# A change to a kernel

A Trainium2 kernel in raw Bass. Each change is traced through the code before it is run; then its result is given, and at the end why.

## The inputs

From the reference program:

~~~python
D_MODEL = 1024
BATCH = 1
SEQ = 256
DEPTH = 2
CTX_LEN = 256
GRID_W = 64
EPS = 1e-6
BR_WIDTH = D_MODEL // 2
N_BRANCH = 3
DA_SUB = 64
DA_VDIM = 2 * DA_SUB
DA_HEADS = BR_WIDTH // DA_VDIM
DA_QK = DA_HEADS * 2 * DA_SUB
BLOCK_Q = 128
ROPE_BASE = 10000.0
ROPE_NF = DA_SUB // 4
HY_WIDTH = BR_WIDTH
HY_SHORT = 3
HY_BANDS = 16
HY_EMB = 1 + 2 * HY_BANDS
HY_HIDDEN = 64
HY_TARGET = 1e-2
HY_FAST_DECAY = 0.3
HY_SLOW_DECAY = 1.5
HY_MIN_DECAY = math.log(HY_TARGET) / HY_SLOW_DECAY
HY_MAX_DECAY = math.log(HY_TARGET) / HY_FAST_DECAY
GM_WIDTH = BR_WIDTH
GM_GROUPS = 8
GM_CHUNK = 128
COL_K = 0
COL_V = COL_K + DA_QK
COL_Q = COL_V + BR_WIDTH
COL_GA = COL_Q + DA_QK
COL_HY = COL_GA + BR_WIDTH
COL_GB = COL_HY + 3 * HY_WIDTH
COL_GM = COL_GB + BR_WIDTH
COL_GC = COL_GM + 2 * GM_WIDTH
COL_MG = COL_GC + BR_WIDTH
COL_END = COL_MG + N_BRANCH * D_MODEL
N_HEADS = 16
HEAD_DIM = 64
ATTN_DIM = N_HEADS * HEAD_DIM
ROT_DIM = HEAD_DIM // 4
ROPE_THETA = 500000.0
D_FF = 2816
def setup_inputs(seed=0):
    out = dict(first_inputs(seed))
    for name, value in second_inputs(seed + 1).items():
        if name != "x":
            out[name + "_2"] = value
    return out
def setup_inputs(seed=0):
    import zlib
    import numpy as np
    out = dict(_drawn_inputs(seed))
    spreads = {}
    factors = {'da_lambda': 5.81,
     'da_subln': 4.72,
     'hy_short_b': 3.471,
     'gm_ln_g': 8.0,
     'gm_ln_b': 8.0,
     'gm_bs': 2.708,
     'ffn1_norm_2': 5.003,
     'mix_norm_2': 7.568,
     'ffn2_norm_2': 5.536,
     'kv_norm_2': 8.0,
     'final_norm_2': 2.722}
    for name, (base, spread) in spreads.items():
        noise = np.random.default_rng([zlib.crc32(name.encode()), seed]).standard_normal(out[name].shape)
        drawn = base * np.exp(spread * noise) if base else spread * noise
        out[name] = __import__('jax').numpy.asarray(drawn.astype(out[name].dtype))
    for name, factor in factors.items():
        out[name] = (out[name] * factor).astype(out[name].dtype)
    return out
~~~

## The kernel

This version passes the check below. Parts that the changes do not touch are left out, as marked.

~~~python
import math
from contextlib import ExitStack
import concourse.bass as bass
import numpy as np
from concourse import mybir
F32 = mybir.dt.float32
F32R = mybir.dt.float32r
ALU = mybir.AluOpType
ACT = mybir.ActivationFunctionType
AX_X = mybir.AxisListType.X
P = 128
T = 256
TT = T // P
D = 1024
KD = D // P
# ... lines 16 to 19 left out
FPAIRS = FF // (2 * P)
HEADS_A, SUB = 4, 64
HEADS_B, HD = 16, 64
SLOT = 1024
RING = 3
SEG = 3 * P
# ... lines 26 to 39 left out
FFN_SLOTS = 3 * FF // P
SCORES, TURN, HEADS_OUT, MISC = 2, 4, 5, 7
# ... lines 42 to 55 left out
    out, at = {}, 0
# ... lines 57 to 60 left out
def build(nc, weights, x_in, ctx_in, cols_in, consts_in, filter_consts_in, layer_in, filter_in, lam_in, out):
# ... lines 62 to 82 left out
    dram = dram_pass[1] + PASS_SLOTS
# ... lines 84 to 90 stand in the diff
        dram += n
# ... lines 92 to 98 left out
    with ctx:
        def sb(name, shape, dt=F32):
            return ctx.enter_context(nc.sbuf_tensor(name, shape, dt))
        def sem(name):
            return ctx.enter_context(nc.semaphore(name))
        PS = ctx.enter_context(nc.psum_tensor("PS", [P, 8, 512], F32))
# ... lines 105 to 108 left out
        cx = sb("cx", [P, KD, T])
        h_hi = sb("h_hi", [P, KD, T], F32R)
# ... lines 111 to 118 stand in the diff
        consts = sb("consts", [P, nconsts])
        layer = sb("layer", [P, nlayer])
# ... lines 121 to 124 left out
        zeros = sb("zeros", [P, P], mybir.dt.bfloat16)
# ... lines 126 to 132 left out
        stat = sb("stat", [P, 88])
        arena = sb("arena", [P, 10752])
        def col(name, j=0, n=1):
            a = col_at[name][0] + j
            return cols[:, a:a + n]
        def const(name):
            a, b = const_at[name]
            return consts[:, a:b]
# ... lines 141 to 143 left out
        def scratch(a, n, **kw):
            return arena[:, a:a + n]
# ... lines 146 to 149 left out
        rstd = scratch(10496, 256)
# ... lines 151 to 154 left out
        rope_raw = scratch(0, 1024).rearrange("p (b n) -> p b n", b=2)
# ... lines 156 to 188 left out
        ada_raw = [raw[:, 0, :], raw[:, 1, :], raw[:, 2, :], scratch(8192, SLOT)]
# ... lines 190 to 195 stand in the diff
        probs2 = scratch(3584, 4 * SEG).rearrange("p (b h n) -> p b h n", b=2, h=2)
        probs2_t = scratch(5120, 4 * SEG).rearrange("p (b h n) -> p b h n", b=2, h=2)
# ... lines 198 to 213 left out
        ln_rs = stat[:, 70:72]
        dots = stat[:, 72:74]
# ... lines 216 to 221 stand in the diff
        subln_g = by_layer[:, :, 1:2]
# ... lines 223 to 227 left out
        w_used = sem("w_used")
# ... lines 229 to 235 left out
        dve_chain = sem("dve_chain")
# ... lines 237 to 253 left out
        src_ready = sem("src_ready")
        sq_ready = sem("sq_ready")
        ms_ready = sem("ms_ready")
        rt_ready = sem("rt_ready")
        norm_v = sem("norm_v")
        norm_hi = sem("norm_hi")
        norm_lo = sem("norm_lo")
# ... lines 261 to 263 left out
        rope_in = sem("rope_in")
        rope_rot = sem("rope_rot")
        rope_out = sem("rope_out")
# ... lines 267 to 290 left out
        sel_ready = sem("sel_ready")
# ... lines 292 to 297 stand in the diff
        act_ready = sem("act_ready")
        sc2_done = sem("sc2_done")
        nm2_ready = sem("nm2_ready")
        biased_ready = sem("biased_ready")
# ... lines 302 to 308 left out
        qkv_evac = sem("qkv_evac")
# ... lines 310 to 313 left out
        def at(value, i, per):
            return value if i is None else i * per + value
        def f32(ap):
            return ap.bitcast(F32)
# ... lines 318 to 326 left out
        def taken(p, j):
            if ON_CTX[p]:
                return dve_evac, TAKEN_BASE[p] + j + 1
            if j < 4:
                return rope_in, ROPE_BASE[p] + j + 1
            return dve_evac, TAKEN_BASE[p] + j - 4 + 1
# ... lines 333 to 339 stand in the diff
            return sq_behind if nid in (0, 1) else sq
# ... lines 341 to 401 left out
        def _(pe):
# ... lines 403 to 408 left out
            def project(c, dst, i=None, per=0, tiles=None, hi=h_hi, lo=h_lo, nk=KD):
                slot_ready(c, i, per)
                r = c % RING
                for kk in range(nk):
                    if tiles is not None:
                        pe.wait_ge(*tiles(kk))
# ... lines 415 to 417 left out
                mm.then_inc(w_used, 1)
# ... lines 419 to 425 stand in the diff
                    for t in range(TT):
# ... lines 427 to 432 stand in the diff
            def norm(nid):
                bank = NORM_BANK(nid)
                for c in range(4):
                    pe.wait_ge(sq_ready, 4 * MS_ORDER.index(nid) + c + 1)
                    for kk in (2 * c, 2 * c + 1):
                        mm = pe.matmul(PS[:, bank, 0:T], ones[:, :], squares_of(nid)[:, kk, :], start=(kk == 0),
                                       stop=(kk == KD - 1))
                mm.then_inc(ms_ready, 1)
            def normed_tiles(nid_lo):
                return lambda kk: (norm_lo, KD * nid_lo + kk + 1)
# ... lines 443 to 518 left out
            def rotate(n, perm):
                pe.wait_ge(rope_in, n + 1)
                if n >= 1:
                    pe.wait_ge(rope_out, n)
                pe.matmul(PS[:, MISC, :], const(perm), rope_raw[:, n % 2, :], start=True,
                          stop=True).then_inc(rope_rot, 1)
# ... lines 525 to 662 left out
            def branch_sum(p, j):
                if j >= 2:
                    pe.wait_ge(src_ready, 4 * OUT_EVENT[p] + j - 1)
                pair(start[f"pass{p}_wo"] + 2 * j, 4 + j % 2,
                     tiles=(lambda kk: (m_lo, KD * p + kk + 1)) if j == 0 else None)
# ... lines 668 to 674 left out
            def down(c, s, f, i, per, last):
                slot_ready(c, i, per)
                r = c % RING
                for o in range(KD):
                    w = slice(o * P, o * P + P)
# ... lines 680 to 690 stand in the diff
                    pair(c + 2, 2 * s + 1, i, 12)
                def downs(c, s, i, base, last=False):
                    pe.wait_ge(act_ready, base if i is None else i * 2 + base)
# ... lines 694 to 700 stand in the diff
                        gate_up(c, (1 + e) % 2, i, g + 2 + e)
                        downs(c + 4, e % 2, i, a_ + 1 + e)
                for pr in (9, 10):
                    c = c0 + 4 + 6 * (pr - 1)
                    gate_up(c, pr % 2, None, g + pr + 1)
# ... lines 706 to 718 stand in the diff
                if unit >= 1 or n >= 1:
# ... lines 720 to 725 left out
            def values2(n, unit):
# ... lines 727 to 729 left out
                for h in range(2):
                    o, c = HD * h, unit * P + HD * h
                    pe.matmul(PS[o:o + HD, 6, 0:T], v2[:, 0, c:c + HD], probs2_t[:, unit % 2, h, 0:T],
                              start=True, stop=False)
# ... lines 734 to 763 stand in the diff
                    if j >= 2:
                        pe.wait_ge(src_ready, 4 * event + j - 1)
                    pair(c0 + 2 * j, 4 + j % 2, hi=g_hi, lo=g_lo,
                         tiles=(lambda kk: (o2_ready, 8 * n + kk + 1)) if j == 0 else None)
# ... lines 768 to 805 left out
            run_pass(2)
# ... lines 807 to 836 stand in the diff
            chain = [0]
            def link(ins):
                chain[0] += 1
                ins.then_inc(act_chain, 1)
                act.wait_ge(act_chain, chain[0])
# ... lines 842 to 853 left out
            def splits(c, n=2):
                for j in range(n):
                    split(c + j + RING)
# ... lines 857 to 864 left out
            def root(nid):
                act.wait_ge(ms_ready, MS_ORDER.index(nid) + 1)
                nc.scalar.activation(rt, PS[:, NORM_BANK(nid), 0:T], ACT.Sqrt, bias=eps[:, 0:1]).then_inc(rt_ready, 1)
            def norm(nid, src, event=None):
                squares(nid, src, event)
                root(nid)
            def high(nid_lo, shift=None, hi=h_hi):
                for kk in range(KD):
                    act.wait_ge(norm_v, KD * nid_lo + kk + 1)
                    if shift is None:
                        ins = nc.scalar.activation(hi[:, kk, :], normed_of(nid_lo)[:, kk, :], ACT.Copy)
                    else:
                        ins = nc.scalar.activation(hi[:, kk, :], normed_of(nid_lo)[:, kk, :], ACT.Identity, bias=shift(kk))
                    ins.then_inc(norm_hi, 1)
# ... lines 879 to 931 left out
            def run_pass(p):
# ... lines 933 to 973 left out
                each, per, ahead = (5, MERGE_TURN, 2) if p == 1 else (3, 9, 0)
                with act.Fori(0, 4) as i:
                    for b in range(3):
# ... lines 977 to 980 left out
                        act.wait_ge(w_used, i * per + (c + 3))
# ... lines 982 to 984 left out
                act.wait_ge(w_used, start[f"pass{p}_wo"])
                for kk in range(KD):
                    nc.scalar.activation(h_hi[:, kk, :], merged[:, kk, :], ACT.Copy).then_inc(m_hi, 1)
                act.wait_ge(m_lo, KD * (p + 1))
# ... lines 989 to 1013 stand in the diff
                b = unit % 2
                act.wait_ge(nm2_ready, 8 * n + unit + 1)
                for h in range(2):
                    m = 4 * b + h
                    nc.scalar.activation(probs2[:, b, h, 0:P], biased[:, b, h, 0:P], ACT.Exp,
                                         bias=neg_max[:, m:m + 1], accum_out=den[:, m:m + 1])
                    ins = nc.scalar.activation(probs2[:, b, h, P:SEG], biased[:, b, h, P:SEG], ACT.Exp,
                                               bias=neg_max[:, m + 2:m + 3], accum_out=den[:, m + 2:m + 3])
                ins.then_inc(p2_ready, 1)
            def take_turned2(n, unit):
                act.wait_ge(turned2, 8 * n + unit + 1)
                nc.scalar.activation(probs2_t[:, unit % 2, :, :], PS[:, TURN:TURN + 2, 0:SEG], ACT.Copy).then_inc(p2t_ready, 1)
# ... lines 1026 to 1038 stand in the diff
            sines(0)
            sines(1)
# ... lines 1041 to 1071 left out
            high(3, lambda kk: mod[:, 1, kk, 0:1])
            keys_queries(2)
# ... lines 1074 to 1103 stand in the diff
        def _(dve):
            V = nc.vector
            chain = [0]
            def link(ins):
                chain[0] += 1
                ins.then_inc(dve_chain, 1)
                dve.wait_ge(dve_chain, chain[0])
            def split(c, i=None, per=0):
                if i is None and c >= TOTAL:
                    return
                r = c % RING
                dve.wait_ge(w_hi_ready, c + 1 if i is None else i * per + (c + 1))
                V.tensor_tensor(w_lo[:, r, :], raw[:, r, :], f32(w_hi[:, r, :]), ALU.subtract).then_inc(w_lo_ready, 1)
            def splits(c, n=2):
                for j in range(n):
                    split(c + j + RING)
            def norm_rstd(nid):
                dve.wait_ge(rt_ready, MS_ORDER.index(nid) + 1)
                link(V.reciprocal(rstd, rt))
            def norm_split(nid, nid_lo, src, g, shift=None, hi=h_hi, lo=h_lo):
# ... lines 1124 to 1127 left out
                def low(kk):
                    dve.wait_ge(norm_hi, KD * nid_lo + kk + 1)
                    if shift is None:
                        ins = V.tensor_tensor(lo[:, kk, :], normed_of(nid_lo)[:, kk, :], f32(hi[:, kk, :]), ALU.subtract)
                    else:
                        ins = V.scalar_tensor_tensor(lo[:, kk, :], normed_of(nid_lo)[:, kk, :], shift(kk), f32(hi[:, kk, :]),
                                                     ALU.add, ALU.subtract)
                    ins.then_inc(norm_lo, 1)
                scale_(0)
                scale_(1)
                for kk in range(KD):
# ... lines 1139 to 1145 stand in the diff
                for kk in range(KD):
# ... lines 1147 to 1155 stand in the diff
                else:
                    dve.wait_ge(w_used, at(c + 2, i, MERGE_TURN))
                if m == 0 and turn > 0:
                    dve.wait_ge(ada_turned, at(turn, i, 1))
                n = 2 if i is None else 4
                V.tensor_copy(ada_rows[0:n, m * T:(m + 1) * T], PS[0:n, banks[m % 2], 0:T]).then_inc(ada_rows_ready, 1)
            def ada_take(turn, bank, i=None):
                dve.wait_ge(ada_turned, at(turn + 1, i, 1))
                dst = mod_raw[:, 12 * turn:12 * turn + 12] if i is None else mod_raw[:, bass.ds(i * 12, 12)]
                V.tensor_copy(dst, PS[:, bank, 0:12]).then_inc(ada_taken, 1)
# ... lines 1166 to 1168 left out
            def mod_vectors(l):
                dve.wait_ge(ada_taken, ADA_TURNS * (l + 1))
                m = mod_raw[:, :].rearrange("p (f w) -> p f w", w=2)
                for w in range(2):
                    ins = V.tensor_tensor(mod[:, l, :, w], m[:, :, w], col(f"ada_b{l}", 0, 24), ALU.add)
                link(ins)
                for w in range(2):
                    V.scalar_tensor_tensor(gain[:, l, :, w], mod[:, l, KD:2 * KD, w], 1.0, col(f"norm_pre{l}", 0, KD),
                                           ALU.add, ALU.mult)
                    ins = V.tensor_tensor(gate[:, l, :, w], mod[:, l, 2 * KD:3 * KD, w], col(f"norm_post{l}", 0, KD),
# ... lines 1179 to 1218 left out
                def two(t):
                    return const(t).rearrange("p (o t) -> p o t", o=1).to_broadcast([P, 2, T])
# ... lines 1221 to 1227 left out
            def take_values(c, bank, dst, done):
                dve.wait_ge(w_used, c + 2)
                V.tensor_copy(dst, PS[:, bank, :].rearrange("p (t c) -> p t c", t=TT)).then_inc(done, 1)
# ... lines 1231 to 1296 left out
            def run_pass(p):
# ... lines 1298 to 1358 left out
                for c in range(KB):
                    ins = V.scalar_tensor_tensor(y[:, c, :], u[:, c, :], col(f"conv_bias{l}", c),
# ... lines 1361 to 1394 left out
                for kk in range(KD):
                    dve.wait_ge(m_hi, KD * p + kk + 1)
                    V.tensor_tensor(h_lo[:, kk, :], merged[:, kk, :], f32(h_hi[:, kk, :]), ALU.subtract).then_inc(m_lo, 1)
            def take_branch_sum(p, j):
                c = start[f"pass{p}_wo"] + 2 * j
                split(c + RING)
                dve.wait_ge(w_used, c + 2)
# ... lines 1402 to 1422 stand in the diff
                    lo = act_lo[:, s, :, :].rearrange("p f t -> p (f t)")
                    V.tensor_copy(hi, act_f).then_inc(act_hi_ready, 1)
# ... lines 1425 to 1434 stand in the diff
                        post(c, (1 + e) % 2, i, 1 + e)
                        downs(c + 4, i)
                for pr in (9, 10):
                    c = c0 + 4 + 6 * (pr - 1)
# ... lines 1439 to 1455 stand in the diff
                link(V.reduce_max(mx[:, 4 * b + 2:4 * b + 4], biased[:, b, :, P:SEG], AX_X))
                V.tensor_scalar(neg_max[:, 4 * b:4 * b + 4], mx[:, 4 * b:4 * b + 4], -1.0, None, ALU.mult).then_inc(nm2_ready, 1)
            def normalize2(n, unit):
# ... lines 1459 to 1461 left out
                for h in range(2):
                    m = 4 * b + h
                    V.tensor_scalar(probs2[:, b, h, 0:P], probs2[:, b, h, 0:P], rden[:, m:m + 1], None, ALU.mult)
                    ins = V.tensor_scalar(probs2[:, b, h, P:SEG], probs2[:, b, h, P:SEG], rden[:, m + 2:m + 3], None, ALU.mult)
                ins.then_inc(p2n_ready, 1)
# ... lines 1467 to 1504 stand in the diff
            V.memset(zeros[:, :], 0.0)
# ... lines 1506 to 1510 left out
            V.tensor_tensor(c_parts[:, :, 2:4], cond, f32(c_parts[:, :, 0:2]), ALU.subtract).then_inc(cond_ready, 1)
# ... lines 1512 to 1555 left out
            keys_queries(2)
# ... lines 1557 to 1590 stand in the diff
    out = {"ident": np.eye(P)}
# ... lines 1592 to 1644 left out
    lo, hi = math.log(1e-2) / 1.5, math.log(1e-2) / 0.3
# ... lines 1646 to 1652 left out
def pack(inputs):
    g = {n: np.asarray(a) for n, a in inputs.items()}
    slots = []
    def tiles(w, lo=0, hi=None):
        w = w[:, lo:hi]
        for c in range(0, w.shape[1], P):
            slots.append(w[:, c:c + P].reshape(KD, P, P).transpose(1, 0, 2).reshape(P, SLOT))
    def token(w, lo=0, hi=None):
# ... lines 1661 to 1681 left out
    def ffn(n, l):
        gate, up, down = (g[f"ffn{n}_w_{x}_2"][l] for x in ("gate", "up", "down"))
        for p in range(FPAIRS + 1):
            if p < FPAIRS:
                tiles(gate, 2 * P * p, 2 * P * (p + 1))
                tiles(up, 2 * P * p, 2 * P * (p + 1))
            if p >= 1:
# ... lines 1689 to 1696 stand in the diff
    token(g["kv_w_2"], D, 2 * D)
# ... lines 1698 to 1749 left out
~~~

## The check

Each version is built for the chip and then run in the instruction-level simulator with its race detector on. The run must end, and the outputs must be finite and agree with the reference within bounds. A version can fail by a data race, a semaphore race, a deadlock, NaN or inf, wrong values, a read of memory that it has not written, or a refusal by the build. The simulator fills memory that was never written with NaN and refuses most reads of bytes that still belong to an earlier tile. The race detector takes semaphore waits and drains, with what follows from them, as order. Queue order serves between TensorE's matmuls and transposes, except in the row-tile case below; on another engine it does not order a compute instruction's write after an earlier compute instruction's read, whatever the distance. It also counts as data races, when nothing orders them, two engines on one PSUM bank and 32-partition quadrant, reads included; two matmuls from different row tiles of one tiling mode into one bank and quadrant; and two Pool instructions in which different Q7 cores both read or both write the same 16 partitions, the cores being counted from each operand's start partition. A wait on an engine's compute instruction covers its earlier compute instructions. Most reads of SBUF or PSUM bytes last written under another tensor's name are refused, padding included.

## Change 1, to the kernel above

~~~diff
--- before.py
+++ after.py
@@ -84,7 +84,7 @@
     for p in (0, 2):
         start[f"pass{p}_merge"] = start[f"pass{p}"] + MERGE_AT
         start[f"pass{p}_wo"] = start[f"pass{p}"] + MERGE_AT + MERGE_SLOTS
-    tail = [("ffn0", FFN_SLOTS), ("qkv0", 24), ("wo0", 8), ("ffn1", FFN_SLOTS), ("kv", 16),
+    tail = [("ffn0", FFN_SLOTS), ("vqk0", 24), ("wo0", 8), ("ffn1", FFN_SLOTS), ("kv", 16),
             ("ffn2", FFN_SLOTS), ("q1", 8), ("wo1", 8), ("ffn3", FFN_SLOTS)]
     for name, n in tail:
         stretch(name, dram, n)
@@ -111,8 +111,9 @@
         h_lo = sb("h_lo", [P, KD, T], F32R)
         g_hi = sb("g_hi", [P, 12, T], F32R)
         g_lo = sb("g_lo", [P, 12, T], F32R)
-        q = sb("q", [P, KD, T])
-        k = sb("k", [P, KD, T])
+        qk = sb("qk", [P, 2 * KD, T])
+        q = qk[:, 0:KD, :]
+        k = qk[:, KD:2 * KD, :]
         v = sb("v", [P, 4, BR])
         v2 = v[:, :, :].rearrange("p (t a) c -> p t (a c)", a=2)
         cols = sb("cols", [P, ncols])
@@ -190,6 +191,8 @@
         ada_raw += [x[:, 4 * j:4 * j + 4, :].rearrange("p k t -> p (k t)") for j in range(2)]
         silu = scratch(4608, 1024).rearrange("p (b n) -> p b n", b=2)
         act_f = scratch(5632, 512)
+        gate_in = scratch(6144, 1024).rearrange("p (b n) -> p b n", b=2)
+        rstd_pair = rstd.rearrange("p (o t) -> p o t", o=1).to_broadcast([P, 2, T])
         act_hi = g_hi[:, 0:4, :].rearrange("p (b f) t -> p b f t", b=2)
         act_lo = g_lo[:, 0:4, :].rearrange("p (b f) t -> p b f t", b=2)
         biased = scratch(2048, 4 * SEG).rearrange("p (b h n) -> p b h n", b=2, h=2)
@@ -216,6 +219,7 @@
         dot_exp = stat[:, 74:76]
         lam = stat[:, 76:77]
         wden = stat[:, 80:82]
+        rstd_tok = stat[:, 56:58]
         signal = stat[:, 82:83]
         by_layer = stat[:, 84:88].rearrange("p (l n) -> p l n", l=DEPTH)
         neg_lam = by_layer[:, :, 0:1]
@@ -292,6 +296,10 @@
         m_hi = sem("m_hi")
         m_lo = sem("m_lo")
         gu_free = sem("gu_free")
+        gate_normed = sem("gate_normed")
+        silu_scaled = sem("silu_scaled")
+        rstd_ready = sem("rstd_ready")
+        rstd_turned = sem("rstd_turned")
         silu_ready = sem("silu_ready")
         act_raw = sem("act_raw")
         act_hi_ready = sem("act_hi_ready")
@@ -333,7 +341,7 @@
         def act_pairs(p, j):
             return 10 * p + j + 1
         def NORM_BANK(nid):
-            return 0 if nid == 0 else 2
+            return 0 if nid == 0 else MISC if nid in (8, 10, 12) else 2
         def normed_of(nid_lo):
             return sq_behind if nid_lo == 0 else normed
         def squares_of(nid):
@@ -419,7 +427,7 @@
             def pair(c, bank, i=None, per=0, tiles=None, hi=h_hi, lo=h_lo):
                 project(c, PS[:, bank, 0:T], i, per, tiles, hi, lo)
                 project(c + 1, PS[:, bank, T:2 * T], i, per, None, hi, lo)
-            def token_pair(c, bank, hi=h_hi, lo=h_lo):
+            def token_pair(c, bank, hi=h_hi, lo=h_lo, tiles=None):
                 for half in range(2):
                     slot_ready(c + half, None, 0)
                     r = (c + half) % RING
@@ -427,6 +435,8 @@
                         tok = slice(t * P, t * P + P)
                         for j in range(4):
                             kk, w = 4 * half + j, slice(j * T, (j + 1) * T)
+                            if tiles is not None and t == 0:
+                                pe.wait_ge(*tiles(kk))
                             mm = mm3(PS[:, bank, t * T:(t + 1) * T], hi[:, kk, tok], lo[:, kk, tok], w_hi[:, r, w], w_lo[:, r, w],
                                      kk == 0 and t == 0, kk == KD - 1, skip_group_check=True)
                     mm.then_inc(w_used, 1)
@@ -680,11 +690,8 @@
                     mm = mm3(PS[:, 4 + o // 2, (o % 2) * T:(o % 2 + 1) * T], w_hi[:, r, w], w_lo[:, r, w],
                              act_hi[:, s, f, :], act_lo[:, s, f, :], False, last, skip_group_check=True)
                 mm.then_inc(w_used, 1)
-            def ffn(n, nid_lo):
+            def ffn(n, nid_lo, nid=None):
                 c0 = start[f"ffn{n}"]
-                for b in range(4):
-                    pe.matmul(PS[:, 4 + b, :], zeros[:, :], zeros[:, 0:1].to_broadcast([P, 512]), start=True, stop=False,
-                              skip_group_check=True)
                 def gate_up(c, s, i, base, tiles=None):
                     pe.wait_ge(gu_free, base if i is None else i * 2 + base)
                     pair(c, 2 * s, i, 12, tiles)
@@ -694,7 +701,16 @@
                     for f in range(2):
                         down(c + f, s, f, i, 12, last)
                 g, a_ = 13 * n, FPAIRS * n
-                gate_up(c0, 0, None, g + 1, normed_tiles(nid_lo))
+                pe.wait_ge(gu_free, g + 1)
+                pair(c0, 0, None, 12, normed_tiles(nid_lo))
+                if nid is not None:
+                    norm(nid)
+                for b in range(4):
+                    pe.matmul(PS[:, 4 + b, :], zeros[:, :], zeros[:, 0:1].to_broadcast([P, 512]), start=True, stop=False,
+                              skip_group_check=True)
+                pair(c0 + 2, 1, None, 12)
+                if nid is not None:
+                    pe.wait_ge(rt_ready, MS_ORDER.index(nid) + 1)
                 with pe.Fori(0, 4) as i:
                     for e in range(2):
                         c = c0 + 4 + 6 * e
@@ -706,13 +722,12 @@
                     downs(c + 4, (pr - 1) % 2, None, a_ + pr)
                 downs(c0 + FFN_SLOTS - 2, 10 % 2, None, a_ + 11, True)
             def scores2(n, unit):
-                if unit >= 2:
-                    pe.wait_ge(biased_ready, 8 * n + unit - 1)
+                if unit >= 1:
+                    pe.wait_ge(biased_ready, 8 * n + unit)
                 for h in range(2):
                     s = slice(HD * h, HD * h + HD)
-                    bank = SCORES - 2 * (unit % 2) + h
-                    pe.matmul(PS[:, bank, 0:P], q[s, unit, 0:P], k[s, unit, 0:P], start=True, stop=True)
-                    mm = pe.matmul(PS[:, bank, P:SEG], q[s, unit, P:T], k[s, unit, :], start=True, stop=True)
+                    pe.matmul(PS[:, SCORES + h, 0:P], q[s, unit, 0:P], k[s, unit, 0:P], start=True, stop=True)
+                    mm = pe.matmul(PS[:, SCORES + h, P:SEG], q[s, unit, P:T], k[s, unit, :], start=True, stop=True)
                 mm.then_inc(sc2_done, 1)
             def turn2(n, unit):
                 pe.wait_ge(p2n_ready, 8 * n + unit + 1)
@@ -734,30 +749,48 @@
                     mm = pe.matmul(PS[o:o + HD, 6, P:T], v2[:, 1, c:c + HD], probs2_t[:, unit % 2, h, T:SEG],
                                    start=False, stop=True)
                 mm.then_inc(pv2_done, 1)
-            def attention2(n):
-                scores2(n, 0)
-                scores2(n, 1)
-                for unit in range(8):
-                    turn2(n, unit)
-                    if unit + 2 < 8:
-                        scores2(n, unit + 2)
-                    values2(n, unit)
-            def projected(c0, n0, npairs, nid_lo):
-                for j in range(npairs):
-                    if j >= 2:
-                        pe.wait_ge(rope_in, n0 + j - 1)
-                    pair(c0 + 2 * j, j % 2, tiles=normed_tiles(nid_lo) if j == 0 else None)
-                    if j >= 1:
-                        rotate(n0 + j - 1, "perm_b")
-            def values_projected(c0, n0, taken_):
-                for j in range(4):
-                    if j < 2:
-                        pe.wait_ge(rope_in, n0 + j)
-                    else:
-                        pe.wait_ge(qkv_evac, taken_ + j - 1)
-                    token_pair(c0 + 2 * j, j % 2)
-                    if j == 0:
-                        rotate(n0, "perm_b")
+            def projected_tile(c0, n0, tile, nid_lo, nid):
+                pr = tile // 2
+                if pr >= 2 and tile % 2 == 0:
+                    pe.wait_ge(rope_in, n0 + pr - 1)
+                project(c0 + tile, PS[:, pr % 2, (tile % 2) * T:(tile % 2 + 1) * T],
+                        tiles=normed_tiles(nid_lo) if nid is not None and tile == 0 else None)
+                if nid is not None and tile == 0:
+                    norm(nid)
+            def attention_a(c0, n0):
+                for unit in range(-2, 8):
+                    ahead, nxt = unit + 2, unit + 1
+                    if ahead < 8:
+                        projected_tile(c0, n0, 2 * ahead, None, None)
+                    if 0 <= nxt < 8:
+                        pe.wait_ge(rope_out, n0 + nxt + 1)
+                        scores2(0, nxt)
+                    if unit >= 0:
+                        turn2(0, unit)
+                    if ahead < 8:
+                        projected_tile(c0, n0, 2 * ahead + 1, None, None)
+                    if unit >= 0:
+                        values2(0, unit)
+                    if ahead < 8:
+                        rotate(n0 + ahead, "perm_b")
+            def attention_b(c0, n0, nid_lo, nid):
+                for unit in range(-3, 8):
+                    ahead, nxt = unit + 3, unit + 1
+                    if ahead < 8:
+                        projected_tile(c0, n0, ahead, nid_lo, nid)
+                    if 0 <= nxt < 8:
+                        pe.wait_ge(rope_out, n0 + nxt // 2 + 1)
+                        scores2(1, nxt)
+                    if unit >= 0:
+                        turn2(1, unit)
+                        values2(1, unit)
+                    if ahead < 8 and ahead % 2 == 1:
+                        rotate(n0 + ahead // 2, "perm_b")
+            def rstd_columns():
+                pe.wait_ge(rstd_ready, 1)
+                for t in range(TT):
+                    mm = pe.matmul(PS[:, MISC, t:t + 1], rstd[:, t * P:(t + 1) * P], const("ident")[:, 0:1], start=True, stop=True)
+                mm.then_inc(rstd_turned, 1)
             def out_proj(n, event, name):
                 c0 = start[name]
                 for j in range(4):
@@ -807,30 +840,34 @@
             for j in range(4):
                 branch_sum(2, j)
             norm(6)
-            norm(7)
-            ffn(0, 4)
-            norm(8)
-            projected(start["qkv0"], 8, 8, 5)
-            values_projected(start["qkv0"] + 16, 15, 0)
-            pe.wait_ge(rope_out, 16)
+            ffn(0, 4, 7)
+            for j in range(4):
+                token_pair(start["vqk0"] + 2 * j, j, tiles=normed_tiles(5) if j == 0 else None)
+                if j == 0:
+                    norm(8)
+                if j == 1:
+                    rstd_columns()
             pe.wait_ge(qkv_evac, 4)
-            attention2(0)
+            attention_a(start["vqk0"] + 8, 8)
             out_proj(0, 7, "wo0")
-            norm(9)
-            ffn(1, 6)
-            norm(10)
-            projected(start["kv"], 16, 4, 7)
-            values_projected(start["kv"] + 8, 19, 4)
-            norm(11)
+            ffn(1, 6, 9)
+            for j in range(4):
+                pair(start["kv"] + 2 * j, j, tiles=normed_tiles(7) if j == 0 else None, hi=g_hi, lo=g_lo)
+                if j == 0:
+                    norm(10)
+                if j == 1:
+                    rstd_columns()
+                if j >= 1:
+                    rotate(16 + j - 1, "perm_b")
+            for j in range(4):
+                pe.wait_ge(rope_in, 16 + j + 1)
+                token_pair(start["kv"] + 8 + 2 * j, j, g_hi, g_lo)
+                if j == 0:
+                    rotate(19, "perm_b")
             ffn(2, 8)
-            norm(12)
-            projected(start["q1"], 20, 4, 9)
-            rotate(23, "perm_b")
-            pe.wait_ge(rope_out, 24)
-            attention2(1)
+            attention_b(start["q1"], 20, 9, 12)
             out_proj(1, 10, "wo1")
-            norm(13)
-            ffn(3, 10)
+            ffn(3, 10, 13)
             norm(14)
         @block.scalar
         def _(act):
@@ -989,25 +1026,26 @@
             def ffn(n):
                 c0 = start[f"ffn{n}"]
                 def post(c, s, i, base, sbase):
-                    for j in range(3):
-                        split(c + j + RING, i, 12)
-                    act.wait_ge(gu_free, base if i is None else i * 2 + base)
-                    act.wait_ge(w_used, c + 4 if i is None else i * 12 + (c + 4))
-                    nc.scalar.activation(silu[:, s, :], PS[:, 2 * s, :], ACT.Silu).then_inc(silu_ready, 1)
+                    split(c + RING, i, 12)
+                    split(c + 1 + RING, i, 12)
+                    act.wait_ge(gu_free, at(base, i, 2))
+                    act.wait_ge(gate_normed, at(sbase, i, 2))
+                    nc.scalar.activation(silu[:, s, :], gate_in[:, s, :], ACT.Silu).then_inc(silu_ready, 1)
+                    split(c + 2 + RING, i, 12)
                     split(c + 3 + RING, i, 12)
                 def downs(c, i):
                     for f in range(2):
                         split(c + f + RING, i, 12)
-                g = 13 * n
-                post(c0, 0, None, g + 1, 0)
+                g, a_ = 13 * n, FPAIRS * n
+                post(c0, 0, None, g + 1, a_ + 1)
                 with act.Fori(0, 4) as i:
                     for e in range(2):
                         c = c0 + 4 + 6 * e
-                        post(c, (1 + e) % 2, i, g + 2 + e, 0)
+                        post(c, (1 + e) % 2, i, g + 2 + e, a_ + 2 + e)
                         downs(c + 4, i)
                 for pr in (9, 10):
                     c = c0 + 4 + 6 * (pr - 1)
-                    post(c, pr % 2, None, g + pr + 1, 0)
+                    post(c, pr % 2, None, g + pr + 1, a_ + pr + 1)
                     downs(c + 4, None)
                 downs(c0 + FFN_SLOTS - 2, None)
             def exps2(n, unit):
@@ -1026,13 +1064,40 @@
             def heads_high(n, unit):
                 act.wait_ge(pv2_done, 8 * n + unit + 1)
                 nc.scalar.activation(g_hi[:, unit, :], PS[:, 6, 0:T], ACT.Copy).then_inc(o2_hi, 1)
-            def attention2(n):
-                exps2(n, 0)
-                for unit in range(8):
-                    if unit + 1 < 8:
-                        exps2(n, unit + 1)
-                    take_turned2(n, unit)
-                    heads_high(n, unit)
+            def attention_a(c0):
+                for unit in range(-2, 8):
+                    ahead, nxt = unit + 2, unit + 1
+                    if ahead < 8:
+                        split(c0 + 2 * ahead + RING)
+                    if unit >= 0:
+                        take_turned2(0, unit)
+                    if 0 <= nxt < 8:
+                        exps2(0, nxt)
+                    if ahead < 8:
+                        split(c0 + 2 * ahead + 1 + RING)
+                    if unit >= 0:
+                        heads_high(0, unit)
+            def attention_b(c0):
+                for unit in range(-3, 8):
+                    ahead, nxt = unit + 3, unit + 1
+                    if ahead < 8:
+                        split(c0 + ahead + RING)
+                    if unit >= 0:
+                        take_turned2(1, unit)
+                    if 0 <= nxt < 8:
+                        exps2(1, nxt)
+                    if unit >= 0:
+                        heads_high(1, unit)
+            def gained(nid_lo, event, gains, nid, c0=None, hi=h_hi):
+                for j in range(4):
+                    if c0 is not None:
+                        splits(c0 + 2 * j)
+                    act.wait_ge(src_ready, 4 * event + j + 1)
+                    for kk in (2 * j, 2 * j + 1):
+                        nc.scalar.activation(hi[:, kk, :], x[:, kk, :], ACT.Copy, scale=col(gains, kk)).then_inc(norm_hi, 1)
+                    if nid is not None:
+                        nc.scalar.activation(squares_of(nid)[:, 2 * j:2 * j + 2, :], x[:, 2 * j:2 * j + 2, :],
+                                             ACT.Square).then_inc(sq_ready, 1)
             act.wait_ge(ones_ready, 1)
             act.wait_ge(cols_loaded, 16)
             nc.scalar.activation(c_act[:, :], col("cond", 0, 16), ACT.Silu).then_inc(cond_act, 1)
@@ -1074,30 +1139,28 @@
             run_pass(2)
             splits(start["pass2_wo"], 8)
             norm(6, branch_out, OUT_EVENT[2])
-            norm(7, x, 5)
-            high(4)
+            gained(4, 5, "ffn10", 7)
+            root(7)
             ffn(0)
-            norm(8, x, 6)
-            high(5)
-            splits(start["qkv0"], 24)
-            attention2(0)
-            splits(start["wo0"], 8)
-            norm(9, x, 7)
-            high(6)
+            gained(5, 6, "mix0", 8)
+            splits(start["vqk0"], 2)
+            root(8)
+            splits(start["vqk0"] + 2, 6)
+            attention_a(start["vqk0"] + 8)
+            gained(6, 7, "ffn20", 9, start["wo0"])
+            root(9)
             ffn(1)
-            norm(10, x, 8)
-            high(7)
-            splits(start["kv"], 16)
-            norm(11, x, 8)
-            high(8)
+            gained(7, 8, "kv_norm", 10, hi=g_hi)
+            splits(start["kv"], 2)
+            root(10)
+            gained(8, 8, "ffn11", None)
+            splits(start["kv"] + 2, 14)
             ffn(2)
-            norm(12, x, 9)
-            high(9)
-            splits(start["q1"], 8)
-            attention2(1)
-            splits(start["wo1"], 8)
-            norm(13, x, 10)
-            high(10)
+            gained(9, 9, "mix1", 12)
+            root(12)
+            attention_b(start["q1"])
+            gained(10, 10, "ffn21", 13, start["wo1"])
+            root(13)
             ffn(3)
             norm(14, x, 11)
         @block.vector
@@ -1139,7 +1202,13 @@
                     if kk + 2 < KD:
                         scale_(kk + 2)
                     low(kk)
+            def rstd_signal():
+                V.memset(signal, 0.0).then_inc(rstd_ready, 1)
             def post_norm(p, nid):
+                take = post_norm_pairs(p, nid)
+                for j in range(4):
+                    take(j)
+            def post_norm_pairs(p, nid):
                 dst = sources(p)
                 l, w = LAYER_OF[p], 1 if ON_CTX[p] else 0
                 norm_rstd(nid)
@@ -1147,9 +1216,10 @@
                     ins = V.scalar_tensor_tensor(branch_out[:, kk, :], branch_out[:, kk, :], gate[:, l, kk, w:w + 1], rstd,
                                                  ALU.mult, ALU.mult)
                 link(ins)
-                for c in range(4):
-                    s = slice(2 * c, 2 * c + 2)
+                def take(j):
+                    s = slice(2 * j, 2 * j + 2)
                     V.tensor_tensor(dst[:, s, :], dst[:, s, :], branch_out[:, s, :], ALU.add).then_inc(src_ready, 1)
+                return take
             def ada_piece(c, turn, m, banks, i=None):
                 if i is None:
                     dve.wait_ge(ada_used, ADA_TURN * turn + 2 * m + 2)
@@ -1402,21 +1472,54 @@
                 V.tensor_copy(branch_out[:, 2 * j:2 * j + 2, :],
                               PS[:, 4 + j % 2, :].rearrange("p (k t) -> p k t", k=2)).then_inc(src_ready, 1)
                 split(c + 1 + RING)
-            def rope_copy(n, bank, c):
+            def rope_copy(n, bank, c, scaled=False):
                 dve.wait_ge(w_used, c + 2)
                 if n >= 2:
                     dve.wait_ge(rope_rot, n - 1)
-                V.tensor_copy(rope_raw[:, n % 2, :], PS[:, bank, :]).then_inc(rope_in, 1)
+                if scaled:
+                    ins = V.tensor_tensor(rope_raw[:, n % 2, :].rearrange("p (k t) -> p k t", k=2),
+                                          PS[:, bank, :].rearrange("p (k t) -> p k t", k=2), rstd_pair, ALU.mult)
+                else:
+                    ins = V.tensor_copy(rope_raw[:, n % 2, :], PS[:, bank, :])
+                ins.then_inc(rope_in, 1)
                 dve.wait_ge(rope_in, n + 1)
-            def ffn(n):
+            def gained(nid_lo, gains, makes, hi=h_hi, lo=h_lo):
+                def low(j):
+                    for kk in (2 * j, 2 * j + 1):
+                        dve.wait_ge(norm_hi, KD * nid_lo + kk + 1)
+                        V.scalar_tensor_tensor(lo[:, kk, :], x[:, kk, :], col(gains, kk), f32(hi[:, kk, :]), ALU.mult,
+                                               ALU.subtract).then_inc(norm_lo, 1)
+                for j in range(4):
+                    makes(j)
+                    if j >= 1:
+                        low(j - 1)
+                low(3)
+            def down_sum(n):
+                def take(j):
+                    dve.wait_ge(w_used, start[f"ffn{n}"] + FFN_SLOTS)
+                    s = slice(2 * j, 2 * j + 2)
+                    V.scalar_tensor_tensor(x[:, s, :], PS[:, 4 + j, :].rearrange("p (k t) -> p k t", k=2), 0.5, x[:, s, :],
+                                           ALU.mult, ALU.add).then_inc(src_ready, 1)
+                return take
+            def ffn(n, nid=None):
                 c0 = start[f"ffn{n}"]
                 V.memset(signal, 0.0).then_inc(gu_free, 2)
-                def post(c, s, i, pr):
+                def post(c, s, i, pr, nid=None):
+                    b = FPAIRS * n + pr + 1
+                    def two(t):
+                        return t.rearrange("p (k t) -> p k t", k=2)
                     split(c + RING, i, 12)
-                    split(c + 1 + RING, i, 12)
+                    if nid is not None:
+                        split(c + 1 + RING, i, 12)
+                        norm_rstd(nid)
+                    dve.wait_ge(w_used, at(c + 2, i, 12))
+                    V.tensor_tensor(two(gate_in[:, s, :]), two(PS[:, 2 * s, :]), rstd_pair, ALU.mult).then_inc(gate_normed, 1)
+                    if nid is None:
+                        split(c + 1 + RING, i, 12)
+                    dve.wait_ge(silu_ready, at(b, i, 2))
+                    link_at(V.tensor_tensor(two(silu[:, s, :]), two(silu[:, s, :]), rstd_pair, ALU.mult), b, i)
                     split(c + 2 + RING, i, 12)
-                    b = FPAIRS * n + pr + 1
-                    dve.wait_ge(silu_ready, at(b, i, 2))
+                    dve.wait_ge(w_used, at(c + 4, i, 12))
                     V.tensor_tensor(act_f, silu[:, s, :], PS[:, 2 * s + 1, :], ALU.mult).then_inc(gu_free, 1)
                     dve.wait_ge(gu_free, at(13 * n + 2 + pr + 1, i, 2))
                     hi = act_hi[:, s, :, :].rearrange("p f t -> p (f t)")
@@ -1425,10 +1528,13 @@
                     dve.wait_ge(act_hi_ready, at(b, i, 2))
                     V.tensor_tensor(lo, act_f, f32(hi), ALU.subtract).then_inc(act_ready, 1)
                     split(c + 3 + RING, i, 12)
+                def link_at(ins, b, i):
+                    ins.then_inc(silu_scaled, 1)
+                    dve.wait_ge(silu_scaled, at(b, i, 2))
                 def downs(c, i):
                     for f in range(2):
                         split(c + f + RING, i, 12)
-                post(c0, 0, None, 0)
+                post(c0, 0, None, 0, nid)
                 with dve.Fori(0, 4) as i:
                     for e in range(2):
                         c = c0 + 4 + 6 * e
@@ -1439,17 +1545,11 @@
                     post(c, pr % 2, None, pr)
                     downs(c + 4, None)
                 downs(c0 + FFN_SLOTS - 2, None)
-                dve.wait_ge(w_used, c0 + FFN_SLOTS)
-                for j in range(4):
-                    s = slice(2 * j, 2 * j + 2)
-                    V.scalar_tensor_tensor(x[:, s, :], PS[:, 4 + j, :].rearrange("p (k t) -> p k t", k=2), 0.5, x[:, s, :],
-                                           ALU.mult, ALU.add).then_inc(src_ready, 1)
             def softmax2(n, unit, table):
                 b = unit % 2
-                bank = SCORES - 2 * b
                 dve.wait_ge(sc2_done, 8 * n + unit + 1)
                 bias = const(table).rearrange("p (o s) -> p o s", o=1).to_broadcast([P, 2, SEG])
-                V.scalar_tensor_tensor(biased[:, b, :, :], PS[:, bank:bank + 2, 0:SEG], HD ** -0.5, bias, ALU.mult,
+                V.scalar_tensor_tensor(biased[:, b, :, :], PS[:, SCORES:SCORES + 2, 0:SEG], HD ** -0.5, bias, ALU.mult,
                                        ALU.add).then_inc(biased_ready, 1)
                 dve.wait_ge(biased_ready, 8 * n + unit + 1)
                 V.reduce_max(mx[:, 4 * b:4 * b + 2], biased[:, b, :, 0:P], AX_X)
@@ -1467,38 +1567,57 @@
             def heads_low(n, unit):
                 dve.wait_ge(o2_hi, 8 * n + unit + 1)
                 V.tensor_tensor(g_lo[:, unit, :], PS[:, 6, 0:T], f32(g_hi[:, unit, :]), ALU.subtract).then_inc(o2_ready, 1)
-            def attention2(n, table):
-                softmax2(n, 0, table)
-                for unit in range(8):
-                    if unit + 1 < 8:
-                        softmax2(n, unit + 1, table)
-                    normalize2(n, unit)
+            def attention_a(c0, n0, table):
+                for unit in range(-2, 8):
+                    ahead, nxt = unit + 2, unit + 1
+                    if 0 <= nxt < 8:
+                        rope_turn(n0 + nxt, qk[:, nxt:nxt + KD + 1:KD, :], "cos_b", "sin_b")
                     if unit >= 1:
-                        heads_low(n, unit - 1)
-                heads_low(n, 7)
-            def rope_phase(c0, n0, dsts):
-                for j, dst in enumerate(dsts):
-                    split(c0 + 2 * j + RING)
-                    rope_copy(n0 + j, j % 2, c0 + 2 * j)
-                    split(c0 + 2 * j + 1 + RING)
-                    if j >= 1:
-                        rope_turn(n0 + j - 1, dsts[j - 1], "cos_b", "sin_b")
-            def values_phase(c0, n0, dst):
-                for j in range(4):
-                    split(c0 + 2 * j + RING)
-                    take_values(c0 + 2 * j, j % 2, v2[:, :, j * T:(j + 1) * T], qkv_evac)
-                    split(c0 + 2 * j + 1 + RING)
-                    if j == 0:
-                        rope_turn(n0, dst, "cos_b", "sin_b")
-            def out_proj(name):
-                c0 = start[name]
-                for j in range(4):
+                        heads_low(0, unit - 1)
+                    if ahead < 8:
+                        split(c0 + 2 * ahead + RING)
+                    if 0 <= nxt < 8:
+                        softmax2(0, nxt, table)
+                    if ahead < 8:
+                        rope_copy(n0 + ahead, ahead % 2, c0 + 2 * ahead, True)
+                        split(c0 + 2 * ahead + 1 + RING)
+                    if 0 <= nxt < 8:
+                        normalize2(0, nxt)
+                heads_low(0, 7)
+            def attention_b(c0, n0, table):
+                for unit in range(-3, 8):
+                    ahead, nxt = unit + 3, unit + 1
+                    if 0 <= nxt < 8 and nxt % 2 == 0:
+                        rope_turn(n0 + nxt // 2, q[:, nxt:nxt + 2, :], "cos_b", "sin_b")
+                    if unit >= 1:
+                        heads_low(1, unit - 1)
+                    if 0 <= nxt < 8:
+                        softmax2(1, nxt, table)
+                    if ahead < 8:
+                        split(c0 + ahead + RING)
+                        if ahead % 2 == 1:
+                            rope_copy(n0 + ahead // 2, (ahead // 2) % 2, c0 + ahead - 1, True)
+                    if 0 <= nxt < 8:
+                        normalize2(1, nxt)
+                heads_low(1, 7)
+            def rstd_columns(turn):
+                dve.wait_ge(rstd_turned, turn + 1)
+                link(V.tensor_copy(rstd_tok, PS[:, MISC, 0:TT]))
+            def take_normed_values(c, bank, dst):
+                dve.wait_ge(w_used, c + 2)
+                for t in range(TT):
+                    ins = V.tensor_scalar(dst[:, t, :], PS[:, bank, t * T:(t + 1) * T], rstd_tok[:, t:t + 1], None, ALU.mult)
+                ins.then_inc(qkv_evac, 1)
+            def out_sum(name):
+                def take(j):
+                    c0 = start[name]
                     s = slice(2 * j, 2 * j + 2)
                     split(c0 + 2 * j + RING)
                     dve.wait_ge(w_used, c0 + 2 * j + 2)
                     V.tensor_tensor(x[:, s, :], x[:, s, :], PS[:, 4 + j % 2, :].rearrange("p (k t) -> p k t", k=2),
                                     ALU.add).then_inc(src_ready, 1)
                     split(c0 + 2 * j + 1 + RING)
+                return take
             def pairs_of(t):
                 return [t[:, 2 * j:2 * j + 2, :] for j in range(4)]
             V.memset(ones[:, :], 1.0 / D)
@@ -1557,34 +1676,56 @@
             run_pass(2)
             for j in range(4):
                 take_branch_sum(2, j)
-            post_norm(2, 6)
-            norm_split(7, 4, x, lambda kk: col("ffn10", kk))
-            ffn(0)
-            norm_split(8, 5, x, lambda kk: col("mix0", kk))
-            rope_phase(start["qkv0"], 8, pairs_of(q) + pairs_of(k))
-            values_phase(start["qkv0"] + 16, 15, pairs_of(k)[3])
-            attention2(0, "bias_dilated")
-            out_proj("wo0")
-            norm_split(9, 6, x, lambda kk: col("ffn20", kk))
-            ffn(1)
-            norm_split(10, 7, x, lambda kk: col("kv_norm", kk))
-            rope_phase(start["kv"], 16, pairs_of(k))
-            values_phase(start["kv"] + 8, 19, pairs_of(k)[3])
-            norm_split(11, 8, x, lambda kk: col("ffn11", kk))
+            gained(4, "ffn10", post_norm_pairs(2, 6))
+            ffn(0, 7)
+            gained(5, "mix0", down_sum(0))
+            c = start["vqk0"]
+            splits(c)
+            norm_rstd(8)
+            rstd_signal()
+            splits(c + 2)
+            rstd_columns(0)
+            for j in range(4):
+                if j >= 2:
+                    split(c + 2 * j + RING)
+                take_normed_values(c + 2 * j, j, v2[:, :, j * T:(j + 1) * T])
+                if j >= 2:
+                    split(c + 2 * j + 1 + RING)
+            attention_a(c + 8, 8, "bias_dilated")
+            gained(6, "ffn20", out_sum("wo0"))
+            ffn(1, 9)
+            gained(7, "kv_norm", down_sum(1), g_hi, g_lo)
+            c = start["kv"]
+            splits(c)
+            norm_rstd(10)
+            rstd_signal()
+            for j in range(4):
+                rope_copy(16 + j, j, c + 2 * j, True)
+                if j >= 1:
+                    splits(c + 2 * j)
+                    rope_turn(16 + j - 1, pairs_of(k)[j - 1], "cos_b", "sin_b")
+            gained(8, "ffn11", lambda j: None)
+            rstd_columns(1)
+            for j in range(4):
+                split(c + 8 + 2 * j + RING)
+                take_normed_values(c + 8 + 2 * j, j, v2[:, :, j * T:(j + 1) * T])
+                split(c + 8 + 2 * j + 1 + RING)
+                if j == 0:
+                    rope_turn(19, pairs_of(k)[3], "cos_b", "sin_b")
             ffn(2)
-            norm_split(12, 9, x, lambda kk: col("mix1", kk))
-            rope_phase(start["q1"], 20, pairs_of(q))
-            rope_turn(23, pairs_of(q)[3], "cos_b", "sin_b")
-            attention2(1, "bias_causal")
-            out_proj("wo1")
-            norm_split(13, 10, x, lambda kk: col("ffn21", kk))
-            ffn(3)
+            gained(9, "mix1", down_sum(2))
+            norm_rstd(12)
+            attention_b(start["q1"], 20, "bias_causal")
+            gained(10, "ffn21", out_sum("wo1"))
+            ffn(3, 13)
+            for j in range(4):
+                down_sum(3)(j)
             norm_rstd(14)
             for kk in range(KD):
                 V.scalar_tensor_tensor(normed[:, kk, :], x[:, kk, :], col("final_norm", kk), rstd, ALU.mult,
                                        ALU.mult).then_inc(out_ready, 1)
 OUT_EVENT = [0, 2, 4]
-MS_ORDER = [0, 2, 1, 4, 3] + list(range(5, 15))
+MS_ORDER = [0, 2, 1, 4, 3] + list(range(5, 11)) + [12, 13, 14]
 def constants():
     f = np.float32
     t = np.arange(T)
@@ -1689,8 +1830,10 @@
                 for f in (2 * p - 2, 2 * p - 1):
                     slots.append(down[f * P:(f + 1) * P, :])
     ffn(1, 0)
-    tiles(g["a_w_qkv_2"][0], 0, 2 * D)
     token(g["a_w_qkv_2"][0], 2 * D, 3 * D)
+    for c in range(0, D, P):
+        tiles(g["a_w_qkv_2"][0], c, c + P)
+        tiles(g["a_w_qkv_2"][0], D + c, D + c + P)
     tiles(g["a_w_o_2"][0])
     ffn(2, 0)
     tiles(g["kv_w_2"], 0, D)
~~~

### Trace

1. Hunks in order.
 - "qkv0" becomes "vqk0" (24 slots); `q` and `k` become views of one `qk`.
 - Adds `gate_in` (arena 6144 to 7168), `rstd_pair`, `rstd_tok` (stat 56:58), and semaphores `gate_normed`, `silu_scaled`, `rstd_ready`, `rstd_turned`.
 - `NORM_BANK` gives MISC (bank 7) for nid 8, 10, 12.
 - PE: `token_pair` takes tiles; `ffn` runs its norm after the first gate pair; `scores2` keeps to banks 2 and 3; adds `projected_tile`, `attention_a`, `attention_b`, `rstd_columns`; new tail.
 - ACT: `post` waits on `gate_normed` and reads `gate_in`; adds interleaved attention and `gained`.
 - DVE: scaling by rstd moves after the projections; adds `post_norm_pairs`, `down_sum`, `out_sum`, `rstd_columns(turn)`, `take_normed_values`.
 - `MS_ORDER` drops 11; `pack` reorders the weights.

2. Names and shapes. `qk[:, nxt:nxt + KD + 1:KD, :]` at nxt=7 is 7:16:8, rows 7 and 15, which is q row 7 and k row 7. `pack` emits V tokens (8 slots), then q tile and k tile alternating (16 slots), as `projected_tile` expects. `gate_in` ends at 7168 of 10752. The `rstd_columns` matmul has lhsT `rstd[:, 128 columns]`, rhs one column of ident and output [128,1]: token t's rstd lands on partition t, since every partition of rstd holds the same row. The second start clears bits, not data. These operands are legal.

3. Counters. gained ids 4 to 10 keep `norm_hi` at KD*nid_lo. Squares are made for 7, 8, 9, 10, 12, 13, four increments each, matching `MS_ORDER`. Events 5 to 11 are post_norm, ffn0, wo0, ffn1, ffn2, wo1, ffn3. `gate_normed` rises 1+8+2=11 per ffn, FPAIRS is 11, and the last down pair waits a_+11.

4. Can `ffn` stall at its start? PE pair(c0) uses slots c0 and c0+1, split earlier. `norm(7)` then needs only ACT squares. ACT `root(7)` follows, then splits c0+3 and c0+4, whose ring slots are freed by `w_used` c0+2. DVE makes their low parts, then rstd, then `gate_in`. PE's up pair needs c0+3, which is available. ACT split c0+5 needs `w_used` c0+3. In the loop, the up pair at c+2, c+3 needs split(c+RING), done before any wait on gate. No cycle.

5. Hazards inside `ffn`. Is `act_f` rewritten over the earlier DVE read in `lo`? DVE waits `w_used` c+4. That use needed slot c+2, whose `w_lo` split follows the previous `lo` operation, so this closes. `silu[s]` is reread by ACT only after a `gate_normed` that follows DVE's read. Norm bank 2 against the second gate pair: PE waits `rt_ready` before the loop.

6. Norms in bank 7. For nid 8, DVE `down_sum` reads bank 7 at j=3 while squares for j=0 may be ready. PE's first token pair waits for all eight `norm_lo`, and `low(3)` follows `makes(3)`. The norm is therefore ordered after that read. The same holds for 10 and 12.

7. `attention_a`, unit -2: tiles 0 and 1 in bank 0, rotate(8) after `rope_in` 9. Unit -1: tile 2, `rope_out` 9, scores for 0, tile 3. Unit 0: tile 4 after `rope_in` n0+1, scores2(1) after `biased_ready` 1. DVE's split c0+7 needs ACT's, which needs `w_used` c0+5, tile 4. Trips proceed to unit 7. Temporaries of `rope_turn` stand in omitted lines.

8. First `rstd_columns`. DVE: norm_rstd(8), then `V.memset(signal, 0.0).then_inc(rstd_ready, 1)`, value 1. PE: `pe.wait_ge(rstd_ready, 1)`. The wait orders both the rstd read and the reuse of bank 7 after ACT's root read, through `rt_ready`. DVE then reads columns 0:2 of MISC after `rstd_turned` 1. PE's next MISC writer, rotate(8), waits for `qkv_evac` 4, which follows. Sound.

9. Second `rstd_columns`, in kv. Does the wait still bind? The threshold is again 1, and the semaphore already stands at 1; no printed line clears it. Other order could come from slots. PE pair j=1 uses c+2 and c+3; DVE's `splits(c)` makes c+3 and c+4 before `norm_rstd(10)`, and ACT's `splits(c)` precedes `root(10)`. Neither orders PE after the root or the reciprocal. PE may thus read rstd (arena 10496) while DVE writes it, and may write bank 7 while ACT reads norm 10 from bank 7. The Trainium skill's PSUM page says two different engines on one bank and quadrant collide even at disjoint bytes. Both accesses are unordered: a data race.

10. When does DVE take the second result? PE in kv j=1 runs `rstd_columns()` and then `rotate(16)`, which writes `PS[:, MISC, :]`, all 512 columns; rotates 17 and 18 follow. DVE reads `PS[:, MISC, 0:TT]` only after rope_turn(18) and `gained(8...)`. Its wait `rstd_turned` 2 was met long before. Columns 0 and 1 hold rotation output by then, so `rstd_tok` is wrong for the kv values. Further, rotate(19) waits only for `rope_in` 20 and `rope_out` 19, both incremented before DVE's read, so PE may write bank 7 during it. That is a second unordered pair.

11. Do the rest hold? ffn(2) reuses rstd of norm 10 for the same x, with `gained(8)` in h while kv reads g. `act_hi` overwrites g rows 0:4 only after DVE waited on all kv `w_used`. In `attention_b`, rotate follows a `rope_in` that follows norm_rstd(12), so bank 7 is ordered there.

12. Weighing. The races of steps 9 and 10 exist on every schedule as missing order. The first is met at the second column turn, ahead of any output comparison. Wrong kv values would also result from step 10, but show only at the end. The race detector is expected to report first, on rstd or PSUM bank 7 in the kv stretch.

Verdict before the run: it fails with a data race (chance of passing: 3 in 100).

### Result

The version failed with a data race.

~~~text
RaceCondition: Single-core race (core 0)
READ(arena) without proper synchronization with prior op WRITE(arena) which is DVE instruction #1469, but this READ is only synchronized with DVE instructions through #1467.
Prior Instruction I-16939 : DVE Reciprocal wait:S[rt_ready]>=11 out=[dt.float32@arena_set+10496:[[10752, 128], [1, 256]]] in=[dt.float32@arena_set+10240:[[10752, 128], [1, 256]]]  update:S[dve_chain]++1
Current Instruction I-9563 :  PE Matmult wait:S[rstd_ready]>=1 out=[dt.float32@PS_set+3584:[[4096, 128], [1, 1]]] in=[dt.float32@consts_set:[[4224, 128], [1, 1]], dt.float32@arena_set+10496:[[10752, 128], [1, 128]]] start_tensor_calc=True stop_tensor_calc=True tile_size=(128, 128) tile_position=(0, 0) 
~~~

## Trying a fix

Steps 9 and 10 found this. PE's `rstd_ready>=1` orders it only through DVE #1467, while Reciprocal #1469, after `rt_ready>=11`, writes `arena` 10496. The repair tried here supplies a threshold per turn, and has DVE copy the columns before `rope_in` 17 releases `rotate(16)`.

~~~diff
--- before.py
+++ after.py
@@ -787,6 +787,6 @@
                     if ahead < 8 and ahead % 2 == 1:
                         rotate(n0 + ahead // 2, "perm_b")
-            def rstd_columns():
-                pe.wait_ge(rstd_ready, 1)
+            def rstd_columns(turn):
+                pe.wait_ge(rstd_ready, turn + 1)
                 for t in range(TT):
                     mm = pe.matmul(PS[:, MISC, t:t + 1], rstd[:, t * P:(t + 1) * P], const("ident")[:, 0:1], start=True, stop=True)
@@ -847,5 +847,5 @@
                     norm(8)
                 if j == 1:
-                    rstd_columns()
+                    rstd_columns(0)
             pe.wait_ge(qkv_evac, 4)
             attention_a(start["vqk0"] + 8, 8)
@@ -857,5 +857,5 @@
                     norm(10)
                 if j == 1:
-                    rstd_columns()
+                    rstd_columns(1)
                 if j >= 1:
                     rotate(16 + j - 1, "perm_b")
@@ -1700,4 +1700,5 @@
             norm_rstd(10)
             rstd_signal()
+            rstd_columns(1)
             for j in range(4):
                 rope_copy(16 + j, j, c + 2 * j, True)
@@ -1706,5 +1707,4 @@
                     rope_turn(16 + j - 1, pairs_of(k)[j - 1], "cos_b", "sin_b")
             gained(8, "ffn11", lambda j: None)
-            rstd_columns(1)
             for j in range(4):
                 split(c + 8 + 2 * j + RING)
~~~

Count 2 of `rstd_ready` follows the second reciprocal, and DVE's copy from bank 7 now precedes `rope_in` 17. The earlier DVE wait should not stall, because PE's second pair needs only slots through c+3, which `splits(c)` has supplied. The risk is a fault that the first one hid in `attention_b` or a later feed-forward stretch, or an overlap of `rstd_tok` with a left-out view of `stat`; both look smaller than the likelihood of a pass. Chance of passing: 82 in 100.

The patched version passed the check.

The pass confirms that the patched order meets the check; the patched version was not run on a chip. The patch cures the fault. It gives up overlap: `rope_copy(16)` now stands behind PE's second pair and column turn. The moved copy was not tested alone. One reading in the try is off: "orders it only through DVE #1467". The first `rstd_signal()` met that wait long before; #1467 fits the first split of `splits(c)`.

## Why change 1 failed

The deciding rule is threshold arithmetic in the code: a wait for at least 1 orders the waiter after the first increment alone, and nothing printed clears the count before the second call. Before the change no printed PE line read `rstd`: `norm_split` computed and used it, ahead of the projections, and the `norm_lo` waits ordered PE after it.

The raised threshold also orders PE behind ACT's root read of bank 7, through `rt_ready`. The second rule is that a PSUM result has to be copied out before the next writer of its columns is released.

A chip would be harmed. Engines are ordered only by semaphores, so PE could read the old or half-written rstd.

The trace in hindsight. Step 9 decided it, and it holds: a second wait for 1 on a count already at 1, with `splits(c)` not ordering PE after the reciprocal.

The result settles the arena race of step 9. The bank 7 overlap with ACT's root in step 9, and step 10's overwrite by `rotate(16)` and overlap with `rotate(19)`, were not run as separate failures. Read from the code they hold. The patched version has none of them: the threshold orders the first, and DVE now copies the columns before `rope_copy(16)` releases the rotations. Step 7 left the temporaries of `rope_turn` to omitted lines. Step 5 misnames one access: ACT reads `gate_in[:, s, :]` and writes `silu[:, s, :]`, it does not reread `silu`; the order that the step gives through `gate_normed` covers that write.

To carry over. When a helper that waits on a never-cleared semaphore is called a second time, check that its threshold rises with the call or that another wait gives the order, and that no later writer reuses its PSUM bank before the result is copied out.
